# A change to a kernel

A Trainium2 kernel in raw Bass. Each change is traced through the code before it is run; then its result is given, and at the end why.

## The inputs

From the reference program:

~~~python
D_MODEL = 1024
BATCH = 1
SEQ = 512
DEPTH = 2
DEC_BATCH = 1
DEC_SEQ = 32
PAST_LEN = 512
CHUNK = 64
EPS = 1e-6
N_AB = (DEPTH + 1) // 2
N_C = DEPTH // 2
H_A = D_MODEL // 256
DK_A = 128
DV_A = 128
CONV_W = 4
A_QK = H_A * DK_A
A_V = H_A * DV_A
CONV_DIM = 2 * A_QK + A_V
H_B = D_MODEL // 256
HD_B = 128
B_W = H_B * HD_B
FOX_QBLK = 128
HQ_C = D_MODEL // 64
HKV_C = HQ_C // 4
G_C = HQ_C // HKV_C
HD_C = 64
WINDOW = 128
NB_C = WINDOW // CHUNK
H_X = 4
HD_X = 128
MEM_LEN = 256
D_FF = 4 * D_MODEL
AB_IN = CONV_DIM + A_V + 2 * H_A + 3 * B_W + H_B
AB_MIX = A_V + B_W
C_IN = (HQ_C + 2 * HKV_C) * HD_C
C_MIX = HQ_C * HD_C
kernel_name = 'hybrid_stream_gdn_fox_swa_step'
~~~

The reference program's inputs, by name, type and shape:

~~~text
x_prompt: float32 [1, 512, 1024]
mem_prompt: float32 [1, 256, 1024]
x_sample: float32 [1, 32, 1024]
state_gdn: float32 [1, 1, 4, 128, 128]
state_gdn_conv: float32 [1, 1, 3, 1536]
cache_fox_k: float32 [1, 1, 512, 4, 128]
cache_fox_v: float32 [1, 1, 512, 4, 128]
cache_fox_logf: float32 [1, 1, 512, 4]
cache_swa_k: float32 [1, 1, 128, 4, 64]
cache_swa_v: float32 [1, 1, 128, 4, 64]
cache_mem_k: float32 [2, 1, 256, 4, 128]
cache_mem_v: float32 [2, 1, 256, 4, 128]
g_mix: float32 [2, 1024]
w_in_ab: float32 [1, 1024, 3596]
conv_w_a: float32 [1, 4, 1536]
a_log_a: float32 [1, 4]
dt_bias_a: float32 [1, 4]
onorm_g_a: float32 [1, 128]
f_bias_b: float32 [1, 4]
w_out_ab: float32 [1, 1024, 1024]
w_in_c: float32 [1, 1024, 1536]
sinks_c: float32 [1, 16]
w_out_c: float32 [1, 1024, 1024]
g_mem: float32 [2, 1024]
w_xkv: float32 [2, 1024, 1024]
g_cross: float32 [2, 1024]
w_xq: float32 [2, 1024, 512]
w_xo: float32 [2, 512, 1024]
g_mlp: float32 [2, 1024]
w_up: float32 [2, 1024, 4096]
w_down: float32 [2, 4096, 1024]
g_final: float32 [1024]
~~~

## The kernel

This version passes the check below. Parts that the changes do not touch are left out, as marked.

~~~python
import concourse.bass as bass
from concourse import mybir
from contextlib import ExitStack
def build_program(nc, t):
    f32, f32r = mybir.dt.float32, mybir.dt.float32r
    ALU, ACT, AX = mybir.AluOpType, mybir.ActivationFunctionType, mybir.AxisListType
    D = t["x_prompt"].shape[2]
    NPT = t["x_prompt"].shape[1]
    NS = t["x_sample"].shape[1]
    N = NPT + NS
    HALF = N // 2
    KT = D // 128
    H = t["state_gdn"].shape[2]
    HD = 128
    NCONV = t["state_gdn_conv"].shape[3] // 128
    CW = t["conv_w_a"].shape[1]
    PAD = CW - 1
    CH = 64
    PAST = t["cache_fox_k"].shape[2]
# ... lines 20 to 24 left out
    NB = DFF // D
    TT = NPT // 128
    NTOK = TT + 1
    EPS = 1e-6
    BIG = 1e30
    TOK = [(j, 128 * j, 128) for j in range(TT)] + [(TT, NPT, NS)]
    UPAD = PAD + NPT + PAD + NS
    GATES = 3 * H
    LIN = {}
# ... lines 34 to 40 left out
    DRAINED = {}
    for name, panels, tpp in order:
        LIN[name] = (p, q, panels, tpp)
        DRAINED[name] = d
        p, q, d = p + panels, q + panels * tpp, d + panels * tpp // (2 if name[:3] == "mlp" else 1)
    PANELS = p
    def last_tile(name):
        return DRAINED[name] + LIN[name][2] * LIN[name][3]
# ... lines 49 to 55 left out
    with ctx:
        def sem(name):
            return ctx.enter_context(nc.semaphore(name))
        cursor = [(nc.sbuf_base + 31) // 32 * 32]
        def place(name, shape, dt=f32, at=None):
            size = 4
            for n in shape[1:]:
                size *= n
            size = (size + 31) // 32 * 32
            if at is None:
                at = cursor[0]
                cursor[0] += size
            return nc.alloc_sbuf_tensor_at(name, shape, dt, offset=at)
        x = place("x", [128, KT, N])
        xh_at = cursor[0]
        xh = place("xh", [128, KT, N], f32r)
        xl_at = cursor[0]
# ... lines 73 to 76 left out
        rstd = place("rstd", [128, N])
        acc_at = cursor[0]
        acc = place("acc", [128, N])
        sq_at = cursor[0]
        sq = place("sq", [128, 2, N])
        probs = place("probs", [128, 3, N], at=acc_at)
        ident = place("ident", [128, 128])
        ones = place("ones", [128, 128])
# ... lines 85 to 98 left out
        eps_col = place("eps_col", [128, 1])
# ... lines 100 to 107 left out
        ARENA = cursor[0]
        peak = [ARENA]
        def arena(*parts):
            out, at = [], ARENA
            for part in parts:
# ... lines 113 to 115 left out
                size = 4
# ... lines 117 to 123 left out
        (ua, z, vb_f, kb_f, qb_f, vb_n, nF, PT0) = arena(
            ("ua", [128, NCONV, UPAD]), ("z", [128, H, N]),
            ("vb_f", [128, H, N]), ("kb_f", [128, H, N]), ("qb_f", [128, H, N]),
            ("vb_n", [128, NTOK, H * HD]), ("nF", [128, H, N]),
            ("PT0", [128, 2, 5 * 128]))
        gates_at = peak[0] - 4 * 2 * 5 * 128
        size = 4 * KT * GATES
# ... lines 131 to 143 stand in the diff
            tt_ = place(name, shape, dt, at=after_gates[0])
            size = 4
# ... lines 146 to 153 left out
        peak[0] = max(peak[0], after_gates[0])
        gat = [ka_at]
        def gbuf(name, shape):
            b = place(name, shape, f32, at=gat[0])
            size = 4
# ... lines 159 to 166 left out
        AT, um, wT, qe, kd = [gbuf(n, [128, 2, H, 128]) for n in ("AT", "um", "wT", "qe", "kd")]
        S = gbuf("S", [128, 3, H, 128])
# ... lines 169 to 176 stand in the diff
            ("kc_rows", [128, HKV * HDC]), ("vc_rows", [128, HKV * HDC]), ("kcT", [128, 2, WIN]),
            ("PTC", [128, 2, 5 * 128]))
# ... lines 179 to 188 left out
        LP = ctx.enter_context(nc.psum_tensor("LP", [128, 4, 512], f32))
        MP = ctx.enter_context(nc.psum_tensor("MP", [128, 4, 512], f32))
# ... lines 191 to 200 left out
        product_done = sem("product_done")
        drained = sem("drained")
        x_loaded, par_loaded, mask_done = sem("x_loaded"), sem("par_loaded"), sem("mask_done")
        param_turned, param_ready = sem("param_turned"), sem("param_ready")
        x_turned, x_done = sem("x_turned"), sem("x_done")
        sq_ready, sq_used, xh_ready, xs_ready = sem("sq_ready"), sem("sq_used"), sem("xh_ready"), sem("xs_ready")
        stat_done, rstd_ready = sem("stat_done"), sem("rstd_ready")
        act_step, dve_step, pe_step = sem("act_step"), sem("dve_step"), sem("pe_step")
        stored = sem("stored")
# ... lines 210 to 216 stand in the diff
                                                           sem("oh_ready"), sem("ol_ready"))
        inv_pe, inv_act, inv_dve = [[sem(f"inv_{e}{half}") for half in range(2)] for e in ("pe", "act", "dve")]
        rec_pe, rec_act, rec_dve = sem("rec_pe"), sem("rec_act"), sem("rec_dve")
        row_pe, row_act, row_dve = sem("row_pe"), sem("row_act"), sem("row_dve")
        s_loaded = sem("s_loaded")
        mem_loaded, mem_act, mem_dve, mem_pe = sem("mem_loaded"), sem("mem_act"), sem("mem_dve"), sem("mem_pe")
        cx_loaded, cx_pe, cx_act = sem("cx_loaded"), sem("cx_pe"), sem("cx_act")
        cc_loaded, cc_pe, cc_act = sem("cc_loaded"), sem("cc_pe"), sem("cc_act")
        y_pe, y_act, y_dve = sem("y_pe"), sem("y_act"), sem("y_dve")
        arena_free = sem("arena_free")
        rows_pe, rows_act = sem("rows_pe"), sem("rows_act")
        head_sq, head_sum, head_ln, head_exp, head_mul = (sem("head_sq"), sem("head_sum"), sem("head_ln"),
# ... lines 229 to 235 stand in the diff
            GROUP[name] = (len(UNITS), len(units))
            UNITS.extend(units)
# ... lines 238 to 306 left out
        def delta_order(j):
# ... lines 308 to 321 left out
                if i >= 2 and (i - 2) % 4 == 0 or not main:
                    out, rec = out + rec[:1], rec[1:]
# ... lines 324 to 329 stand in the diff
                w, c0 = {"in_a": (t["w_in_ab"][0], 0), "in_b": (t["w_in_ab"][0], 16 * 128 + 2 * H),
                         "in_c": (t["w_in_c"][0], 0), "mem": (t["w_xkv"][l], 0), "xq": (t["w_xq"][l], 0),
                         "out": (t["w_out_ab"][0] if l == 0 else t["w_out_c"][0], 0)}[
                             name if name in ("in_a", "in_b", "in_c") else name[:-1]]
                v = w.rearrange("(k p) n -> p k n", p=128)
                return lambda i: v[:, :, bass.ds(c0 + 256 * i, 256)]
            v = t["w_xo"][l].rearrange("(k p) n -> p k n", p=128)
            return lambda i: v[:, :, bass.ds(512 * i, 512)]
        @block.sync
        def _(sp):
# ... lines 340 to 342 left out
            row = 0
# ... lines 344 to 357 left out
            def load(slot, source, kt, panel):
                if not (isinstance(panel, int) and panel < 2):
                    sp.wait_ge(w_lo, panel - 1)
                sp.dma_start(stage[slot][:, :].rearrange("p (k n) -> p k n", k=kt), source
                             ).then_inc(w_loaded[slot], 16)
# ... lines 363 to 366 left out
            def rest(name, kt=KT):
                p0, _, panels, _ = LIN[name]
                src = loads_of(name)
                if panels > 2:
                    with sp.Fori(1, panels // 2) as i:
                        load(0, src(2 * i), kt, p0 + 2 * i)
                        load(1, src(2 * i + 1), kt, p0 + 2 * i + 1)
            def product(name, kt=KT):
                first_pair(name, kt)
                rest(name, kt)
            def mlp(l):
                p0 = LIN[f"mlp{l}"][0]
# ... lines 379 to 400 left out
            sp.wait_ge(x_done, KT)
            w = t["w_in_ab"][0].rearrange("(k p) n -> p k n", p=128)
            sp.dma_start(w_gate[:, :, 0:2 * H], w[:, :, 16 * 128:16 * 128 + 2 * H]).then_inc(gate_in, 16)
            sp.dma_start(w_gate[:, :, 2 * H:3 * H], w[:, :, w.shape[2] - H:w.shape[2]]).then_inc(gate_in, 16)
# ... lines 405 to 423 stand in the diff
            sp.wait_ge(drained, DRAINED["in_c"] + 4)
            sp.dma_start(kc_rows[:, :], t["cache_swa_k"][0, 0].rearrange("p h d -> p (h d)")).then_inc(cc_loaded, 16)
            sp.dma_start(vc_rows[:, :], t["cache_swa_v"][0, 0].rearrange("p h d -> p (h d)")).then_inc(cc_loaded, 16)
            layer_end(1)
            sp.wait_ge(stored, 16 * STORES_TOTAL)
        @block.gpsimd
        def _(pool):
            n = [0]
            def step(inst):
                inst.then_inc(mask_done, 1)
                n[0] += 1
                pool.wait_ge(mask_done, n[0])
# ... lines 436 to 477 left out
        def _(pe):
# ... lines 479 to 490 left out
            TOKENS = ((0, HALF), (HALF, N))
            def pair(free, Pn, tpp, kt, halves, X, ready, after_first=None):
                for s in range(2):
                    pe.wait_ge(w_lo, Pn + s + 1)
                    for i in range(tpp):
                        tt_ = s * tpp + i
                        if free(tt_) is not None:
                            pe.wait_ge(*free(tt_))
                        tile(tt_ % 2, s, 128 * i, None, kt, halves, X, ready if tt_ == 0 else None
# ... lines 500 to 513 stand in the diff
                    if n:
                        pe.wait_ge(rstd_ready, n)
                    for half, (a, b) in enumerate(TOKENS):
                        mm = pe.matmul(MP[:, half, 0:HALF], ones[:, :], acc[:, a:b], start=True, stop=True)
# ... lines 518 to 524 stand in the diff
                    if u >= 2:
                        pe.wait_ge(ex_ready if UNITS[u - 2]["kind"] == "cross" else nm_ready, u - 1)
                    for g in range(U["G"]):
                        at = g * U["nk"]
# ... lines 529 to 533 left out
                def turn(u):
                    U = UNITS[u]
                    P, G_ = U["P"], U["G"]
# ... lines 537 to 539 left out
                    for g in range(G_):
                        at = g * U["nk"]
# ... lines 542 to 547 left out
                def values(u):
                    U = UNITS[u]
# ... lines 550 to 554 left out
                    for g in range(1 if shared else G_):
                        w = (G_ if shared else 1) * P
                        for c, (n, v) in enumerate(U["v"]):
                            at = (c * G_ + g) * P
# ... lines 559 to 562 left out
                for i in range(-1, count + 3):
                    if 2 <= i < count + 2:
                        turn(u0 + i - 2)
                    if i >= 3:
# ... lines 567 to 572 stand in the diff
            pe.transpose(MP[:, 1, 0:PAD * NCONV], conv_rows[:, :], ident[0:PAD * NCONV, 0:PAD * NCONV]
                         ).then_inc(param_turned, 1)
            pe.wait_ge(x_loaded, 16 * NTOK)
            for k in range(KT):
                if k >= 2:
                    pe.wait_ge(x_done, k - 1)
                for j, a, P in TOK:
                    mm = pe.transpose(LP[:, 2 * (k % 2) + j // TT, (a % NPT):(a % NPT) + P],
                                      x_rows[0:P, j, 128 * k:128 * k + 128], ident[0:P, 0:P])
# ... lines 582 to 621 stand in the diff
                    pe.wait_ge(ol_ready, GROUP["fox_p"][0] + GROUP["fox_p"][1])
                    pe.wait_ge(gate_in, 16 * 3)
                    pe.wait_ge(vpast_in, 16)
                for h in range(H):
# ... lines 626 to 629 left out
                    for j in range(nt):
# ... lines 631 to 636 left out
                        if j < TT:
                            mm = pe.matmul(LP[:, b, 128 * j:512], lf.to_broadcast([P, 128]),
                                           upper[0:P, 0:512 - 128 * j], start=(j == 0),
                                           stop=(j == TT - 1), skip_group_check=True)
                        if sample:
                            m = (ones[:, 0:NS] if j < TT else upper[0:NS, 0:NS])
# ... lines 643 to 670 stand in the diff
                nch = 2 if P == 128 else 1
# ... lines 672 to 686 left out
            def inverse(half, name, j):
                _, a, P = TOK[j]
# ... lines 689 to 772 left out
            for j in range(NTOK + 1):
                for what in delta_order(j):
# ... lines 775 to 777 left out
                        recurrence(what[1], j - 1)
# ... lines 779 to 785 stand in the diff
                for k in range(KT):
# ... lines 787 to 860 left out
        def _(act):
            n = [0]
            def step(inst):
                inst.then_inc(act_step, 1)
                n[0] += 1
            def settled():
                act.wait_ge(act_step, n[0])
            def store(dst, src):
                act.dma_start(dst, src).then_inc(stored, 16)
                STORES[0] += 1
            def split(s, need):
                act.wait_ge(w_loaded[s], need)
                act.copy(wh[s][:, :], stage[s][:, :]).then_inc(w_hi, 1)
# ... lines 874 to 877 left out
            def product(name):
                p0, t0, panels, tpp = LIN[name]
                with act.Fori(0, panels // 2) as i:
                    splits(p0, t0, tpp, i)
            def norm(n_, last=False):
                g = n_
                for k in range(KT):
# ... lines 885 to 888 left out
                    if not last:
                        act.activation(xh[:, k, :], x[:, k, :], ACT.Copy, scale=gain(g, k)).then_inc(xh_ready, 1)
            def make_rstd(n_, squared=False):
                act.wait_ge(stat_done, n_ + 1)
                src = MP[:, 0:2, 0:HALF]
                dst = rstd[:, :].rearrange("p (a n) -> p a n", a=2)
                step(act.activation(dst, src, ACT.Ln, bias=eps_col[:, :], scale=1.0 / D))
                settled()
                if squared:
# ... lines 898 to 904 stand in the diff
                    P, nk, s = U["P"], U["nk"], u % 2
                    act.wait_ge(nm_ready, u + 1)
                    for g in range(U["G"]):
                        at = slice(g * nk, (g + 1) * nk)
                        cross = U["kind"] == "cross"
                        inst = act.activation(probs[0:P, u % 3, at], LP[0:P, 2 * s, at] if cross else probs[0:P, u % 3, at],
                                              ACT.Exp, bias=nm[0:P, s, g:g + 1], scale=U["scale"] if cross else 1.0,
                                              accum_out=rs[0:P, s, g:g + 1])
                    if U["kind"] == "swa":
                        inst = act.activation(es[0:P, s, :], es[0:P, s, :], ACT.Exp)
                    inst.then_inc(ex_ready, 1)
                def pt(u):
                    U = UNITS[u]
                    s, w = u % 2, U["P"] * U["G"]
                    act.wait_ge(tr_ready, u + 1)
                    if u >= 2:
                        act.wait_ge(o_ready, u - 1)
                    full = sum(n_ == 128 for n_, _ in U["v"])
                    inst = act.copy(U["PT"][:, s, 0:full * w], MP[:, s, 0:full * w])
                    if full < len(U["v"]):
                        rows = U["v"][-1][0]
                        inst = act.copy(U["PT"][0:rows, s, full * w:full * w + w], MP[0:rows, s, full * w:full * w + w])
                    inst.then_inc(pt_ready, 1)
                def high(u):
                    U = UNITS[u]
                    act.wait_ge(o_ready, u + 1)
                    act.copy(U["hi"], out_bank(U, u)).then_inc(oh_ready, 1)
                for i in range(count + 3):
                    if 2 <= i < count + 2:
                        pt(u0 + i - 2)
                    if i < count:
# ... lines 936 to 941 stand in the diff
            act.wait_ge(param_ready, 1)
            norm(0)
            split(0, 16)
            split(1, 16)
            make_rstd(0)
# ... lines 947 to 953 stand in the diff
            act.wait_ge(gate_dve, 4)
            act.activation(Gb[:, :, :], Gb[:, :, :], ACT.Exp).then_inc(gate_act, 1)
            act.activation(gate_par[:, 0, :], gate_par[:, 0, :], ACT.Exp).then_inc(gate_act, 1)
            act.wait_ge(gate_act, 5)
            act.activation(Gb[:, :, :], Gb[:, :, :], ACT.Ln, bias=one_col[:, :]).then_inc(gate_act, 1)
            act.wait_ge(gate_dve, GATE_LOGF)
            act.activation(Gb[:, :, 0:H], Gb[:, :, 0:H], ACT.Exp, scale=-1.0).then_inc(gate_act, 1)
# ... lines 961 to 982 stand in the diff
                    b = 2 * (h % 2)
                    inst = act.activation(nF[:, h, 0:512], LP[:, b, 0:512], ACT.Copy, scale=-1.0)
# ... lines 985 to 1029 stand in the diff
                nch, par = (2 if P == 128 else 1), j % 2
                act.wait_ge(row_pe, j + 1)
                act.activation(qe[:, par, :, 0:P], MP[:, 0, 0:H * P].rearrange("p (h n) -> p h n", h=H), ACT.Exp)
# ... lines 1033 to 1036 left out
            def inverse(half, name, j):
                _, a, P = TOK[j]
# ... lines 1039 to 1045 left out
                if name == "gram":
                    act.wait_ge(row_act, j + 1)
                    for i in range(2):
                        inst = act.activation(dec[0:P, h0 + i, 0:P], LP[0:P, b0, i * P:i * P + P], ACT.Exp,
                                              bias=gsm[0:P, par, h0 + i:h0 + i + 1])
                elif name == "turns":
                    act.copy(kn[0:P, hs, :], two_heads(b0, 0, 128))
                    for i in range(2):
                        act.activation(vbt[0:P, h0 + i, :], LP[0:P, b0, 256 + 128 * i:384 + 128 * i], ACT.Copy,
                                       scale=Gb[0:P, j, h0 + i:h0 + i + 1])
# ... lines 1056 to 1181 left out
        def _(dve):
            n = [0]
            def step(inst):
                inst.then_inc(dve_step, 1)
                n[0] += 1
                return n[0]
# ... lines 1188 to 1206 left out
            def banks(T):
                s = T % 2
                return LP[:, 2 * s:2 * s + 2, 0:HALF]
            def two(v):
                return v.rearrange("p (a n) -> p a n", a=2)
            def residual_product(name):
                _, t0, panels, tpp = LIN[name]
                with dve.Fori(0, KT // 4) as i:
                    for m in range(4):
                        dve.wait_ge(product_done, t0 + 4 * i + m + 1)
                        dst = x[:, bass.ds(4 * i + m, 1), :].rearrange("p o (a n) -> p (o a) n", a=2)
# ... lines 1218 to 1224 stand in the diff
                    P, nk, s, G_, kind = U["P"], U["nk"], u % 2, U["G"], U["kind"]
                    buf = probs[0:P, u % 3, 0:G_ * nk]
# ... lines 1227 to 1235 left out
                        dve.tensor_scalar(nm[0:P, s, :], nm[0:P, s, :], U["scale"], None, ALU.mult
                                          ).then_inc(nm_ready, 1)
# ... lines 1238 to 1265 left out
                def normed(u):
                    U = UNITS[u]
# ... lines 1268 to 1280 left out
                def low(u):
                    U = UNITS[u]
# ... lines 1283 to 1285 left out
                for i in range(count + 4):
                    turns = ([scored(u0 + i)] if i < count else []) + ([normed(u0 + i - 1)] if 1 <= i <= count else [])
                    while turns:
# ... lines 1289 to 1294 stand in the diff
            step(dve.tensor_scalar(neg_sinks[:, :], sinks[:, :], -1.0, None, ALU.mult))
            for m, w in ((dist_p, 256), (dist_s, WIN + NS)):
# ... lines 1297 to 1309 left out
            dve.tensor_copy(ua[:, :, PAD + NPT:PAD + NPT + PAD].rearrange("p f i -> p i f"),
                            MP[:, 1, 0:PAD * NCONV].rearrange("p (i f) -> p i f", i=PAD)).then_inc(param_ready, 1)
            norm(0)
            dve.wait_ge(gate_act, 1)
            dve.tensor_tensor(wgl[:, :, :], w_gate[:, :, :], wgh[:, :, :].bitcast(f32), ALU.subtract
# ... lines 1315 to 1321 stand in the diff
                    row = ua[:, bass.ds(4 * i + m, 1), :].rearrange("p o n -> p (o n)")
                    dve.tensor_tensor(row[:, PAD:PAD + HALF], LP[:, b, 0:HALF], rstd[:, 0:HALF], ALU.mult)
                    dve.tensor_tensor(row[:, PAD + HALF:PAD + NPT], LP[:, b + 1, 0:NPT - HALF], rstd[:, HALF:NPT],
# ... lines 1325 to 1341 stand in the diff
                return gate_par[:, i:i + 1, :].to_broadcast([128, NTOK, H])
            step(dve.tensor_tensor(G[:, :, H:2 * H], G[:, :, H:2 * H], bc(1), ALU.add))
# ... lines 1344 to 1353 left out
            dve.wait_ge(gate_act, 6)
# ... lines 1355 to 1357 left out
            step(dve.tensor_tensor(Gb[:, :, H:2 * H], Ga[:, :, H:2 * H], bc(0), ALU.mult))
# ... lines 1359 to 1370 stand in the diff
                for i in range(CW):
                    if i == 0:
                        dve.tensor_scalar(b, ua[:, f, 0:NPT], conv_w(0, f), None, ALU.mult)
                        inst = dve.tensor_scalar(e, ua[:, f, PAD + NPT:PAD + NPT + NS], conv_w(0, f), None, ALU.mult)
                    else:
                        dve.wait_ge(conv_dve, 2 + CW * f + i)
                        dve.scalar_tensor_tensor(out=b, in0=ua[:, f, i:i + NPT], scalar=conv_w(i, f), in1=b,
                                                 op0=ALU.mult, op1=ALU.add)
# ... lines 1379 to 1389 stand in the diff
                _, a, P = TOK[j]
# ... lines 1391 to 1395 left out
            def inverse(half, name, j):
                _, a, P = TOK[j]
# ... lines 1398 to 1561 left out
def kernel(**inputs):
# ... lines 1563 to 1573 left out
    _, np_, d = s["x_prompt"]
    ns = s["x_sample"][1]
    _, _, h, dk, dv = s["state_gdn"]
    cw, cdim = s["state_gdn_conv"][2:]
    win, hkv, hdc = s["cache_swa_k"][2:]
    depth, _, mem, hx, hdx = s["cache_mem_k"]
# ... lines 1580 to 1587 left out
    for name, shape in outs:
        t[f"o_{name}"] = nc.dram_tensor(f"o_{name}", shape, _mybir.dt.float32, kind="ExternalOutput").ap()
# ... lines 1590 to 1592 left out
~~~

## The check

Each version is built for the chip and then run in the instruction-level simulator with its race detector on. The run must end, and the outputs must be finite and agree with the reference within bounds. A version can fail by a data race, a semaphore race, a deadlock, NaN or inf, wrong values, a read of memory that it has not written, or a refusal by the build. The simulator fills memory that was never written with NaN and refuses most reads of bytes that still belong to an earlier tile.

## Change 1, to the kernel above

~~~diff
--- before.py
+++ after.py
@@ -131,13 +131,18 @@
         w_gate = place("w_gate", [128, KT, GATES], at=gates_at)
         wgh = place("wgh", [128, KT, GATES], f32r, at=gates_at + size)
         wgl = place("wgl", [128, KT, GATES], f32r, at=gates_at + 2 * size)
-        k_out = place("k_out", [128, 2, H * HD], at=sq_at)
+        k_out = place("k_out", [128, TT, H * HD], at=peak[0] - 4 * (2 * 5 * 128 + H * N))
+        conv_new = place("conv_new", [128, 2, PAD, NCONV], at=gates_at + 3 * size)
+        conv_newT = place("conv_newT", [2 * NCONV * PAD, 128], at=gates_at + 3 * size + 512)
         gT = place("gT", [GATES, N], at=acc_at)
         at = ARENA + 4 * (NCONV * UPAD + H * N)
         at = (at + 31) // 32 * 32
         ka_at = at
         kpT = place("kpT", [128, H, PAST], at=xh_at)
+        kp_rows = place("kp_rows", [128, PAST // 128, H * HD], at=xh_at + 4 * H * PAST)
         vp_n = place("vp_n", [128, PAST // 128, H * HD], at=xl_at)
+        k_out_s = place("k_out_s", [NS, H * HD], at=peak[0])
+        head_squares = place("head_squares", [128, N], at=peak[0] + 4 * H * HD)
         gates_start = peak[0] + 4 * 2 * N
         after_gates = [gates_start]
         def more(name, shape, dt=f32):
@@ -169,8 +174,6 @@
         gsm = gbuf("gsm", [128, 2, 16])
         eg = gbuf("eg", [128, 2, 2, H])
         assert gat[0] <= gates_start
-        conv_new = place("conv_new", [128, 2, PAD, NCONV], at=xl_at)
-        conv_newT = place("conv_newT", [2 * NCONV * PAD, 128], at=xl_at + 1024)
         (q_c, k_c, v_c, v_cn, kc_out, kc_rows, vc_rows, kcT, PTC) = arena(
             ("q_c", [128, 8, N]), ("k_c", [128, 2, N]), ("v_c", [128, 2, N]),
             ("v_cn", [128, NTOK, HKV * HDC]), ("kc_out", [128, 2, HKV * HDC]),
@@ -210,7 +213,7 @@
         relu_ready, hh_ready, hsq_ready, h_ready, down_mul = (sem("relu_ready"), sem("hh_ready"),
                                                               sem("hsq_ready"), sem("h_ready"), sem("down_mul"))
         gate_pe, gate_act, gate_dve = sem("gate_pe"), sem("gate_act"), sem("gate_dve")
-        conv_act, conv_dve, conv_pe = sem("conv_act"), sem("conv_dve"), sem("conv_pe")
+        conv_act, conv_dve = sem("conv_act"), sem("conv_dve")
         turn_pe, turn_act = sem("turn_pe"), sem("turn_act")
         sc_ready, nm_ready, ex_ready, p_ready = sem("sc_ready"), sem("nm_ready"), sem("ex_ready"), sem("p_ready")
         tr_ready, pt_ready, o_ready, oh_ready, ol_ready = (sem("tr_ready"), sem("pt_ready"), sem("o_ready"),
@@ -229,7 +232,7 @@
                                                           sem("head_exp"), sem("head_mul"))
         head_y, head_hi = sem("head_y"), sem("head_hi")
         gate_in, vpast_in = sem("gate_in"), sem("vpast_in")
-        kpast_in = [sem(f"kpast_in{s}") for s in range(2)]
+        kpast_in, conv_turned, conv_out = sem("kpast_in"), sem("conv_turned"), sem("conv_out")
         s_zero, low_done = sem("s_zero"), sem("low_done")
         UNITS, GROUP = [], {}
         def group(name, units):
@@ -324,6 +327,7 @@
             return out + rec
         STORES = [0]
         block = ctx.enter_context(nc.Block())
+        IN_B = (2, 3, 4, 5, 0, 1)
         def loads_of(name):
             l = int(name[-1]) if name[-1].isdigit() else 0
             if name in ("in_a", "in_b", "in_c", "mem0", "mem1", "xq0", "xq1", "out0", "out1"):
@@ -405,19 +409,15 @@
             sp.dma_start(lf_past[:, :, :], t["cache_fox_logf"][0, 0].rearrange("(c p) h -> p c h", p=128)
                          ).then_inc(gate_in, 16)
             rest("in_a")
-            product("in_b")
+            p0 = LIN["in_b"][0]
+            src = loads_of("in_b")
+            for i, panel in enumerate(IN_B):
+                load(i % 2, src(panel), KT, p0 + i)
             first_pair("out0")
-            sp.wait_ge(gate_pe, 1)
-            sp.dma_start(vp_n[:, :, :],
-                         t["cache_fox_v"][0, 0].rearrange("(c p) h d -> p c (h d)", p=128)).then_inc(vpast_in, 16)
-            for c in range(PAST // 128):
-                if c >= 2:
-                    sp.wait_ge(turn_pe, NTOK + c - 1)
-                else:
-                    sp.wait_ge(turn_act, NTOK + 1)
-                sp.dma_start(k_out[:, c % 2, :],
-                             t["cache_fox_k"][0, 0, 128 * c:128 * c + 128].rearrange("p h d -> p (h d)")
-                             ).then_inc(kpast_in[c % 2], 16)
+            sp.wait_ge(product_done, LIN["out0"][1])
+            for dst, src_, signal in ((kp_rows, "cache_fox_k", kpast_in), (vp_n, "cache_fox_v", vpast_in)):
+                sp.dma_start(dst[:, :, :], t[src_][0, 0].rearrange("(c p) h d -> p c (h d)", p=128)
+                             ).then_inc(signal, 16)
             layer_end(0)
             product("in_c")
             first_pair("out1")
@@ -500,14 +500,19 @@
                              ).then_inc(product_done, 1)
                         if tt_ == 0 and after_first is not None:
                             after_first()
-            def product(name, X, ready, kt=KT, halves=TOKENS, after_first=None):
-                p0, _, panels, tpp = LIN[name]
-                d0 = DRAINED[name]
-                pair(lambda n_: (drained, d0 + n_ - 1) if d0 + n_ >= 2 else None, p0, tpp, kt, halves, X, ready,
-                     after_first)
+            def one_pair(name, i, X, ready=None, kt=KT, halves=TOKENS, after_first=None):
+                p0, _, _, tpp = LIN[name]
+                d0 = DRAINED[name] + 2 * tpp * i
+                pair(lambda n_: (drained, d0 + n_ - 1) if not isinstance(d0, int) or d0 + n_ >= 2 else None,
+                     p0 + 2 * i, tpp, kt, halves, X, ready, after_first)
+            def rest(name, X, kt=KT, halves=TOKENS):
+                panels = LIN[name][2]
                 if panels > 2:
                     with pe.Fori(1, panels // 2) as i:
-                        pair(lambda n_: (drained, d0 + 2 * tpp * i + n_ - 1), p0 + 2 * i, tpp, kt, halves, X, None)
+                        one_pair(name, i, X, None, kt, halves)
+            def product(name, X, ready, kt=KT, halves=TOKENS, after_first=None):
+                one_pair(name, 0, X, ready, kt, halves, after_first)
+                rest(name, X, kt, halves)
             def stat(n):
                 def go():
                     pe.wait_ge(sq_used, KT * (n + 1))
@@ -518,7 +523,7 @@
                     mm.then_inc(stat_done, 1)
                 return go
             XS = (xh, xl)
-            def attention(name):
+            def attention(name, also=lambda i: None):
                 u0, count = GROUP[name]
                 def scores(u):
                     U = UNITS[u]
@@ -567,6 +572,7 @@
                         values(u0 + i - 3)
                     if i + 1 < count:
                         scores(u0 + i + 1)
+                    also(i)
             pe.wait_ge(mask_done, MASKS)
             pe.wait_ge(par_loaded, 16 * 16)
             pe.transpose(MP[:, 0, 0:NROW], par_rows[:, :], ident[0:NROW, 0:NROW])
@@ -582,40 +588,39 @@
                 mm.then_inc(x_turned, 1)
             pe.wait_ge(x_done, KT)
             pe.wait_ge(param_ready, 2)
-            product("in_a", XS, (xs_ready, 0), after_first=stat(0))
-            product("in_b", XS, None)
+            one_pair("in_a", 0, XS, (xs_ready, 0), after_first=stat(0))
             pe.wait_ge(gate_act, 1)
             pe.wait_ge(gate_dve, 1)
-            pe.wait_ge(drained, last_tile("in_b"))
+            pe.wait_ge(rstd_ready, 1)
             for k in range(KT):
                 for n_, (w, X) in enumerate(((wgh, xh), (wgh, xl), (wgl, xh))):
                     for half, (a, b) in enumerate(TOKENS):
                         mm = pe.matmul(MP[0:GATES, half, 0:HALF], w[:, k, :], X[:, k, a:b],
                                        start=(k == 0 and n_ == 0), stop=(k == KT - 1 and n_ == 2))
             mm.then_inc(gate_pe, 1)
+            rest("in_a", XS)
             pe.wait_ge(gate_dve, 2)
             for j, a, P in TOK:
                 mm = pe.transpose(MP[0:P, 2, GATES * j:GATES * j + GATES], gT[:, a:a + P], ident[0:GATES, 0:GATES])
             mm.then_inc(gate_pe, 1)
+            def turned(n_, P, source):
+                if n_ >= 4:
+                    pe.wait_ge(turn_act, n_ - 3)
+                for h in range(H):
+                    mm = pe.transpose(MP[0:P, n_ % 4, 128 * h:128 * h + 128], source(h), ident[:, :])
+                mm.then_inc(turn_pe, 1)
+            one_pair("in_b", 0, XS)
+            pe.wait_ge(conv_dve, 1)
+            pe.transpose(MP[0:2 * NCONV * PAD, 3, 0:128], conv_new[:, :, :, :].rearrange("p a i f -> p (a i f)"),
+                         ident[:, :]).then_inc(conv_turned, 1)
+            one_pair("in_b", 1, XS)
+            pe.wait_ge(gate_act, 3)
+            pe.wait_ge(conv_out, 1)
             for j, a, P in TOK:
-                if j >= 2:
-                    pe.wait_ge(turn_act, j - 1)
-                for h in range(H):
-                    pe.transpose(LP[0:P, 2 * (j % 2), 128 * h:128 * h + 128], kb_f[:, h, a:a + P], ident[:, :])
-                for h in range(H):
-                    mm = pe.transpose(LP[0:P, 2 * (j % 2) + 1, 128 * h:128 * h + 128], vb_f[:, h, a:a + P],
-                                      ident[:, :])
-                mm.then_inc(turn_pe, 1)
-            pe.wait_ge(turn_act, NTOK + 1)
-            for c in range(PAST // 128):
-                pe.wait_ge(kpast_in[c % 2], 16 * (c // 2 + 1))
-                if c >= 2:
-                    pe.wait_ge(turn_act, NTOK + 1 + c - 1)
-                for h in range(H):
-                    mm = pe.transpose(LP[:, c % 2, 128 * h:128 * h + 128], k_out[:, c % 2, 128 * h:128 * h + 128],
-                                      ident[:, :])
-                mm.then_inc(turn_pe, 1)
-            pe.wait_ge(turn_act, NTOK + 1 + PAST // 128)
+                turned(j, P, lambda h: kb_f[:, h, a:a + P])
+            one_pair("in_b", 2, XS)
+            for j, a, P in TOK:
+                turned(NTOK + j, P, lambda h: vb_f[:, h, a:a + P])
             def forget_rows(sample):
                 pe.wait_ge(gate_dve, GATE_LOGF)
                 if sample:
@@ -643,28 +648,32 @@
                             mm = pe.matmul(LP[:, b + 1, 0:NS], lf.to_broadcast([P, 128]), m,
                                            start=(j == 0), stop=(j == TT), skip_group_check=True)
                     mm.then_inc(rows_pe, 1)
+            pe.wait_ge(drained, last_tile("in_b"))
             forget_rows(False)
+            pe.wait_ge(kpast_in, 16)
+            for c in range(PAST // 128):
+                turned(2 * NTOK + c, 128, lambda h: kp_rows[:, c, 128 * h:128 * h + 128])
+            pe.wait_ge(turn_act, 2 * NTOK + PAST // 128)
             pe.wait_ge(rows_act, H)
-            attention("fox_p")
+            def delta_sums(i):
+                if i < 0 or i % 2 == 0 or i // 2 >= 2 * H:
+                    return
+                f = i // 2
+                pe.wait_ge(head_sq, f + 1)
+                if f:
+                    pe.wait_ge(head_ln, f)
+                for half, (a, b) in enumerate(TOKENS):
+                    mm = pe.matmul(LP[:, 1 + 2 * half, 0:HALF], ones[:, :], head_squares[:, a:b],
+                                   start=True, stop=True)
+                mm.then_inc(head_sum, 1)
+            attention("fox_p", delta_sums)
+            pe.wait_ge(head_ln, 2 * H)
             forget_rows(True)
             pe.wait_ge(rows_act, 2 * H)
             attention("fox_s")
             pe.wait_ge(ol_ready, GROUP["fox_s"][0] + GROUP["fox_s"][1])
-            def head_sums(first, count):
-                for f in range(first, first + count):
-                    pe.wait_ge(head_sq, f + 1)
-                    if f >= 2:
-                        pe.wait_ge(head_mul, f - 1)
-                    for half, (a, b) in enumerate(TOKENS):
-                        mm = pe.matmul(LP[:, 2 * (f % 2) + half, 0:HALF], ones[:, :], sq[:, f % 2, a:b],
-                                       start=True, stop=True)
-                    mm.then_inc(head_sum, 1)
-            head_sums(0, 2 * H)
-            pe.wait_ge(conv_dve, 1)
-            pe.transpose(MP[0:2 * NCONV * PAD, 0, 0:128], conv_new[:, :, :, :].rearrange("p a i f -> p (a i f)"),
-                         ident[:, :]).then_inc(conv_pe, 1)
             pe.wait_ge(head_mul, 2 * H)
-            pe.wait_ge(conv_act, 2 + NCONV + 1)
+            pe.wait_ge(conv_act, 2 + NCONV)
             pe.wait_ge(gate_act, 7)
             def rows(j):
                 _, a, P = TOK[j]
@@ -779,7 +788,14 @@
                     else:
                         inverse(*what, j)
             pe.wait_ge(rec_act, NTOK)
-            head_sums(2 * H, H)
+            for f in range(2 * H, 3 * H):
+                pe.wait_ge(head_sq, f + 1)
+                if f >= 2 * H + 2:
+                    pe.wait_ge(head_mul, f - 1)
+                for half, (a, b) in enumerate(TOKENS):
+                    mm = pe.matmul(MP[:, 2 * (f % 2) + half, 0:HALF], ones[:, :], sq[:, f % 2, a:b],
+                                   start=True, stop=True)
+                mm.then_inc(head_sum, 1)
             pe.wait_ge(low_done, H)
             def layer_end(l):
                 product(f"out{l}", XS, None)
@@ -898,7 +914,7 @@
                     act.activation(rstd[:, :], rstd[:, :], ACT.Exp, scale=-1.0).then_inc(rstd_ready, 1)
                 else:
                     act.activation(rstd[:, :], rstd[:, :], ACT.Exp, scale=-0.5).then_inc(rstd_ready, 1)
-            def attention(name):
+            def attention(name, also=lambda i: None):
                 u0, count = GROUP[name]
                 def exps(u):
                     U = UNITS[u]
@@ -936,6 +952,7 @@
                         exps(u0 + i)
                     if i >= 3:
                         high(u0 + i - 3)
+                    also(i)
             act.preload_act_table_set("natural_log_exp_and_others")
             act.wait_ge(param_turned, 1)
             act.copy(cols[:, :], MP[:, 0, 0:NROW]).then_inc(param_ready, 1)
@@ -947,7 +964,6 @@
             act.wait_ge(gate_in, 16 * 3)
             act.copy(wgh[:, :, :], w_gate[:, :, :]).then_inc(gate_act, 1)
             product("in_a")
-            product("in_b")
             act.wait_ge(gate_pe, 2)
             act.copy(G[:, 0:TT, :].rearrange("p j c -> p (j c)"), MP[:, 2, 0:GATES * TT]).then_inc(gate_act, 1)
             act.copy(G[0:NS, TT, :], MP[0:NS, 2, GATES * TT:GATES * NTOK]).then_inc(gate_act, 1)
@@ -961,22 +977,38 @@
             act.wait_ge(gate_dve, GATE_LOGF)
             store(t["o_p_fox_logf"][0, 0].rearrange("(j p) h -> p j h", p=128), G[:, 0:TT, 2 * H:3 * H])
             store(t["o_s_fox_logf"][0, 0], G[0:NS, TT, 2 * H:3 * H])
+            act.wait_ge(conv_dve, 2)
+            act.preload_act_table_set("silu_and_others")
+            act.activation(z[:, :, :], z[:, :, :], ACT.Silu).then_inc(conv_act, 2)
+            p0, t0, _, _ = LIN["in_b"]
+            for T in range(NCONV):
+                if T % 2:
+                    act.wait_ge(product_done, t0 + T + 1)
+                    split(T // 2 % 2, 16 * ((p0 + T // 2) // 2 + 2))
+                if T == 7:
+                    for j, a, P in TOK:
+                        row = k_out[:, j, :] if j < TT else k_out_s[:, :]
+                        act.wait_ge(turn_pe, j + 1)
+                        act.copy(row, MP[0:P, j % 4, :]).then_inc(turn_act, 1)
+                    for j, a, P in TOK:
+                        row = k_out[:, j, :] if j < TT else k_out_s[:, :]
+                        act.wait_ge(turn_act, j + 1)
+                        dst = t["o_p_fox_k"][0, 0, a:a + P] if j < TT else t["o_s_fox_k"][0, 0]
+                        store(dst.rearrange("p h d -> p (h d)"), row)
+                act.wait_ge(conv_dve, 2 + CW * (T + 1))
+                act.activation(ua[:, T, 0:N], sq[:, T % 2, :], ACT.Silu).then_inc(conv_act, 1)
+                if T == 4:
+                    act.wait_ge(conv_turned, 1)
+                    act.copy(conv_newT[:, :], MP[0:2 * NCONV * PAD, 3, 0:128]).then_inc(conv_out, 1)
+                    act.wait_ge(conv_out, 1)
+                    R = NCONV * PAD
+                    for s, o in ((0, "o_p_gdn_conv"), (1, "o_s_gdn_conv")):
+                        store(t[o][0, 0].rearrange("i (f p) -> (i f) p", p=128), conv_newT[R * s:R * s + R, :])
+            act.wait_ge(conv_act, 2 + NCONV)
+            act.preload_act_table_set("natural_log_exp_and_others")
             for j, a, P in TOK:
-                act.wait_ge(turn_pe, j + 1)
-                if j >= 2:
-                    act.wait_ge(stored, 16 * STORES[0])
-                step(act.copy(k_out[0:P, j % 2, :], LP[0:P, 2 * (j % 2), :]))
-                act.copy(vb_n[0:P, j, :], LP[0:P, 2 * (j % 2) + 1, :]).then_inc(turn_act, 1)
-                act.wait_ge(turn_act, j + 1)
-                for nm_, src in (("k", k_out[0:P, j % 2, :]), ("v", vb_n[0:P, j, :])):
-                    dst = t[f"o_p_fox_{nm_}"][0, 0, a:a + P] if j < TT else t[f"o_s_fox_{nm_}"][0, 0]
-                    store(dst.rearrange("p h d -> p (h d)"), src)
-            act.wait_ge(stored, 16 * STORES[0])
-            act.nop().then_inc(turn_act, 1)
-            for c in range(PAST // 128):
-                act.wait_ge(turn_pe, NTOK + c + 1)
-                act.copy(kpT[:, :, 128 * c:128 * c + 128].rearrange("p h n -> p h n"),
-                         LP[:, c % 2, :].rearrange("p (h n) -> p h n", h=H)).then_inc(turn_act, 1)
+                act.wait_ge(turn_pe, NTOK + j + 1)
+                act.copy(vb_n[0:P, j, :], MP[0:P, (NTOK + j) % 4, :]).then_inc(turn_act, 1)
             def forget_rows(sample):
                 for h in range(H):
                     act.wait_ge(rows_pe, (H if sample else 0) + h + 1)
@@ -985,45 +1017,52 @@
                     if sample:
                         inst = act.activation(nF[:, h, 512:N], LP[:, b + 1, 0:NS], ACT.Copy, scale=-1.0)
                     inst.then_inc(rows_act, 1)
+            act.wait_ge(stored, 16 * STORES[0])
             forget_rows(False)
-            attention("fox_p")
+            for c in range(PAST // 128):
+                act.wait_ge(turn_pe, 2 * NTOK + c + 1)
+                act.copy(kpT[:, :, 128 * c:128 * c + 128],
+                         MP[:, (2 * NTOK + c) % 4, :].rearrange("p (h n) -> p h n", h=H)).then_inc(turn_act, 1)
+            act.wait_ge(turn_act, 2 * NTOK)
+            for j, a, P in TOK:
+                dst = t["o_p_fox_v"][0, 0, a:a + P] if j < TT else t["o_s_fox_v"][0, 0]
+                store(dst.rearrange("p h d -> p (h d)"), vb_n[0:P, j, :])
+            def delta_rstds(i):
+                f = i // 2
+                if i % 2 or f > 2 * H:
+                    return
+                if f:
+                    act.wait_ge(head_sum, f)
+                    if f >= 2:
+                        act.wait_ge(head_mul, f - 1)
+                    else:
+                        act.wait_ge(drained, last_tile("in_b"))
+                    act.activation(rstd[:, 0:HALF], LP[:, 1, 0:HALF], ACT.Ln, bias=eps_col[:, :])
+                    act.activation(rstd[:, HALF:N], LP[:, 3, 0:HALF], ACT.Ln, bias=eps_col[:, :]
+                                   ).then_inc(head_ln, 1)
+                    act.wait_ge(head_ln, f)
+                    act.activation(rstd[:, :], rstd[:, :], ACT.Exp, scale=-0.5).then_inc(head_exp, 1)
+                if f < 2 * H:
+                    act.activation(head_squares[:, :], ua[:, f, 0:N], ACT.Square).then_inc(head_sq, 1)
+            attention("fox_p", delta_rstds)
             act.wait_ge(ol_ready, sum(GROUP["fox_p"]))
             forget_rows(True)
             attention("fox_s")
-            act.wait_ge(conv_dve, 2)
-            act.preload_act_table_set("silu_and_others")
-            act.activation(z[:, :, :], z[:, :, :], ACT.Silu).then_inc(conv_act, 2)
-            for f in range(NCONV):
-                act.wait_ge(conv_dve, 2 + CW * (f + 1))
-                act.activation(ua[:, f, 0:N], sq[:, f % 2, :], ACT.Silu).then_inc(conv_act, 1)
-            act.wait_ge(conv_act, 2 + NCONV)
-            act.preload_act_table_set("natural_log_exp_and_others")
             def head_square(f, src):
-                if f >= 2:
+                if f >= 2 * H + 2:
                     act.wait_ge(head_sum, f - 1)
                 act.activation(sq[:, f % 2, :], src, ACT.Square).then_inc(head_sq, 1)
             def head_rstd(f, scale):
                 act.wait_ge(head_sum, f + 1)
-                if f >= 2:
-                    act.wait_ge(head_mul, f - 1)
+                act.wait_ge(head_mul, max(f - 1, 2 * H))
                 buf = (rstd, acc)[f % 2]
                 act.activation(buf[:, :].rearrange("p (a n) -> p a n", a=2),
-                               LP[:, 2 * (f % 2):2 * (f % 2) + 2, 0:HALF], ACT.Ln, bias=eps_col[:, :], scale=scale
+                               MP[:, 2 * (f % 2):2 * (f % 2) + 2, 0:HALF], ACT.Ln, bias=eps_col[:, :], scale=scale
                                ).then_inc(head_ln, 1)
                 act.wait_ge(head_ln, f + 1)
                 act.activation(buf[:, :], buf[:, :], ACT.Exp, scale=-0.5).then_inc(head_exp, 1)
-            for f in range(2 * H + 1):
-                if f < 2 * H:
-                    head_square(f, ua[:, f, 0:N])
-                if f:
-                    head_rstd(f - 1, 1.0)
-            act.wait_ge(conv_pe, 1)
-            act.copy(conv_newT[:, :], MP[0:2 * NCONV * PAD, 0, 0:128]).then_inc(conv_act, 1)
-            act.wait_ge(conv_act, 2 + NCONV + 1)
-            R = NCONV * PAD
-            for s, o in ((0, "o_p_gdn_conv"), (1, "o_s_gdn_conv")):
-                store(t[o][0, 0].rearrange("i (f p) -> (i f) p", p=128), conv_newT[R * s:R * s + R, :])
             act.wait_ge(ol_ready, sum(GROUP["fox_s"]))
+            act.wait_ge(stored, 16 * STORES[0])
             act.dma_start(S[:, 2, :, :], t["state_gdn"][0, 0].rearrange("h k v -> k h v")).then_inc(s_loaded, 16)
             def rows(j):
                 _, a, P = TOK[j]
@@ -1218,7 +1257,7 @@
                         dve.tensor_tensor(dst, banks(m), dst, ALU.add).then_inc(x_done, 1)
                         dve.wait_ge(x_done, NORM_BASE[RES[name]] + 4 * i + m + 1)
                         dve.nop().then_inc(drained, 1)
-            def attention(name):
+            def attention(name, also=lambda i: None):
                 u0, count = GROUP[name]
                 def scored(u):
                     U = UNITS[u]
@@ -1289,6 +1328,7 @@
                         turns = [g for g in turns if next(g, "end") != "end"]
                     if i >= 4:
                         low(u0 + i - 4)
+                    also(i)
             step(dve.memset(one_col[:, :], 1.0))
             dve.wait_ge(mask_done, MASKS)
             dve.wait_ge(par_loaded, 16 * 16)
@@ -1315,7 +1355,7 @@
                               ).then_inc(gate_dve, 1)
             dve.wait_ge(rstd_ready, 1)
             ta = LIN["in_a"][1]
-            with dve.Fori(0, NCONV // 4) as i:
+            def four_conv_rows(i):
                 for m in range(4):
                     dve.wait_ge(product_done, ta + 4 * i + m + 1)
                     b = 2 * (m % 2)
@@ -1325,17 +1365,15 @@
                                       ALU.mult)
                     dve.tensor_tensor(row[:, 2 * PAD + NPT:UPAD], LP[:, b + 1, NPT - HALF:HALF], rstd[:, NPT:N],
                                       ALU.mult).then_inc(drained, 1)
+            four_conv_rows(0)
+            dve.wait_ge(gate_pe, 1)
+            dve.tensor_tensor(two(gT[:, :]), MP[0:GATES, 0:2, 0:HALF], two(rstd[0:GATES, :]), ALU.mult
+                              ).then_inc(gate_dve, 1)
+            with dve.Fori(1, NCONV // 4) as i:
+                four_conv_rows(i)
             for m in range(H):
                 dve.wait_ge(product_done, ta + NCONV + m + 1)
                 dve.tensor_tensor(two(z[:, m, :]), banks(m), two(rstd[:, :]), ALU.mult).then_inc(drained, 1)
-            tb = LIN["in_b"][1]
-            for n_, dst in enumerate((qb_f, kb_f, vb_f)):
-                for m in range(H):
-                    dve.wait_ge(product_done, tb + H * n_ + m + 1)
-                    dve.tensor_tensor(two(dst[:, m, :]), banks(m), two(rstd[:, :]), ALU.mult).then_inc(drained, 1)
-            dve.wait_ge(gate_pe, 1)
-            dve.tensor_tensor(two(gT[:, :]), MP[0:GATES, 0:2, 0:HALF], two(rstd[0:GATES, :]), ALU.mult
-                              ).then_inc(gate_dve, 1)
             dve.wait_ge(gate_act, 3)
             dve.wait_ge(par_loaded, 16 * 16)
             def bc(i):
@@ -1359,12 +1397,14 @@
             settled()
             step(dve.tensor_scalar(Gb[:, :, H:2 * H], Gb[:, :, H:2 * H], -1.0, None, ALU.mult))
             dve.tensor_copy(Gb[:, :, 0:H], Ga[:, :, 0:H]).then_inc(gate_dve, 2)
-            attention("fox_p")
-            attention("fox_s")
             dve.tensor_copy(conv_new[:, 0, :, :], ua[:, :, NPT:NPT + PAD].rearrange("p f i -> p i f"))
             dve.tensor_copy(conv_new[:, 1, :, :], ua[:, :, UPAD - PAD:UPAD].rearrange("p f i -> p i f")
                             ).then_inc(conv_dve, 2)
+            tb = LIN["in_b"][1]
             for f in range(NCONV):
+                dve.wait_ge(product_done, tb + f + 1)
+                dve.tensor_tensor(two((kb_f, vb_f, qb_f)[f // H][:, f % H, :]), banks(f), two(rstd[:, :]), ALU.mult
+                                  ).then_inc(drained, 1)
                 if f >= 2:
                     dve.wait_ge(conv_act, 2 + f - 1)
                 b, e = sq[:, f % 2, 0:NPT], sq[:, f % 2, NPT:N]
@@ -1379,11 +1419,15 @@
                         inst = dve.scalar_tensor_tensor(out=e, in0=ua[:, f, PAD + NPT + i:PAD + NPT + i + NS],
                                                         scalar=conv_w(i, f), in1=e, op0=ALU.mult, op1=ALU.add)
                     inst.then_inc(conv_dve, 1)
-            for f in range(2 * H):
-                dve.wait_ge(head_exp, f + 1)
-                dve.scalar_tensor_tensor(out=ua[:, f, 0:N], in0=ua[:, f, 0:N], scalar=HD ** -0.5 if f < H else 1.0,
-                                         in1=(rstd, acc)[f % 2][:, :], op0=ALU.mult, op1=ALU.mult
-                                         ).then_inc(head_mul, 1)
+            def delta_scales(i):
+                f = (i - 3) // 2
+                if i % 2 and 0 <= f < 2 * H:
+                    dve.wait_ge(head_exp, f + 1)
+                    dve.scalar_tensor_tensor(out=ua[:, f, 0:N], in0=ua[:, f, 0:N], in1=rstd[:, :],
+                                             scalar=HD ** -0.5 if f < H else 1.0, op0=ALU.mult, op1=ALU.mult
+                                             ).then_inc(head_mul, 1)
+            attention("fox_p", delta_scales)
+            attention("fox_s")
             dve.wait_ge(gate_act, 7)
             dve.memset(S[:, 0, :, :], 0.0).then_inc(s_zero, 1)
             def rows(j):
~~~

### Trace

1. Hunks in order.
- Placement: `k_out` becomes `[128, TT, H * HD]` over nF; `conv_new`/`conv_newT` go behind the gate weights; `kp_rows` goes in xh; `k_out_s` and `head_squares` go at the arena's end.
- Semaphores: `conv_pe` removed; `kpast_in` single; `conv_turned`, `conv_out` new.
- SP: in_b panels in order `IN_B = (2, 3, 4, 5, 0, 1)`; past K and V are two DMAs after in_b.
- PE: `one_pair`/`rest`; gate product moved after the first in_a pair; K, V, conv and past-K turns in MP banks; head sums inside fox_p on LP banks 1 and 3; last head sums in MP.
- ACT: conv Silu, splits, copies and stores interleaved with in_b; `delta_rstds` inside fox_p.
- DVE: first four conv rows, gT, the rest; conv fused with the in_b drains; `delta_scales` inside fox_p.

2. Sizes: NPT=512, NS=32, N=544, HALF=272, KT=8, H=4, NCONV=12, TT=4, NTOK=5, GATES=12. nF is 4·544·4 = 8704 bytes, PT0 5120. `peak[0] - 4*(1280 + H*N)` is therefore nF's start, and `k_out` needs 8192, inside nF. Gate weights take 3·384 = 1152 bytes of PT0; `conv_new` 288 bytes ends at 1440; `conv_newT` at 1664 ends at 2176, below 5120. `k_out_s` takes 2048 and `head_squares` 2176: 4224, below `gates_start` at 4352. No overlap among live buffers.

3. Does nF or PT0 get written while k or conv stores still read? ACT has `act.wait_ge(stored, 16 * STORES[0])` immediately before `forget_rows(False)`, and both sets of stores are already counted. PT0 is written by ACT later still. That line closes both.

4. Gate product. MP banks 0 and 1 hold the stat sums; `pe.wait_ge(rstd_ready, 1)` follows ACT's read of them. DVE finishes `four_conv_rows(0)`, exactly tiles 0..3 of the pair (2 panels × 2), then waits `gate_pe` 1 and writes gT over acc. PE read acc in stat before the gate matmuls, and matmuls complete in order. The loops then run panels pairs 1..3 on PE and rows 4..11 on DVE, then z. Counts agree.

5. Panel order. Source panels 2,3 are k, 4,5 are v, 0,1 are q; DVE writes `(kb_f, vb_f, qb_f)[f // H]`. They match. ACT's T=1 split needs `16*(p0//2+2)`: the loads in slot 0 up to panel p0+2 number p0/2+2 for even p0. T=3 gives slot 1 with the same count; T=11 gives slot 1 and panel p0+7, the second of out0. The initial two come from the end of `product("in_a")`, whose `splits` body is left out.

6. Can the in_b interleave lock? First trip: DVE f=0 drains tile 0, runs the conv and raises conv_dve to 6; ACT T=0 answers. f=2 drains before waiting conv_act 3. PE then does the conv transpose, which needs conv_dve 1 (raised to 2 before tile 0). Pair 1 needs the T=1 and T=3 splits, both before ACT's waits on `conv_turned` at T=4. ACT's T=4 waits conv_dve 22, so product tile 4 in pair 1, which has started. At T=7 the split of panel 5 comes before the wait for K turns; PE reaches them after pair 1, with `conv_out` raised at T=4. Last trip: f=11 waits conv_act 12, given by T=9. Every wait has an earlier supplier.

7. Bank reuse. K turns n=0..4 use banks 0,1,2,3,0; n=4 waits turn_act 1. Bank 2 is guarded by gate_act 3, bank 3 by conv_out, banks 0/1 by the earlier wait on gate_dve 2. V n=5..9 uses 1,2,3,0,1, each after turn_act n−3. Past K n=10..13 uses 2,3,0,1. Totals reach 14, which is PE's wait. For kb_f, tile 7's wait on drained covers tile 5, so all of k is written; for vb_f, pair 2 covers tile 9.

8. `kp_rows` lies at xh+8192..16384. Who still reads xh? SP waits `product_done` to out0's first tile number, so every in_b matmul is done, and the gate product came earlier. ACT's high writes come after copies that waited turn_pe 14, so the rows were read. PE waits `kpast_in` 16 before reading, and fox_s's V waits `vpast_in`.

9. conv data in sq, probs over acc and sq. DVE writes probs only after sc_ready; PE's scores wait turn_act 14, which ACT gives after conv_act 14. No race there. The squares read ua behind that same wait.

10. Delta norms in fox_p, taking 16 units (its group line is left out). PE odd i=1..15 give f=0..7; ACT even i=0..16 square f and normalise f−1; DVE odd i=3..17 give f=0..7. At ACT i=2: head_sum 1 comes from PE i=1, then Ln, Exp and square 1. PE i=3 needs head_sq 2 and head_ln 1, both from ACT i=2. DVE i=3 needs head_exp 1, from ACT i=2. ACT i=4 needs head_sum 2 (PE i=3) and head_mul 1 (DVE i=3); PE's turn(2) at i=4 needs DVE's normed(2), which runs before DVE's scale at i=3. The pattern repeats, and f=7 ends at DVE i=17 of 0..19. No cycle.

11. Their banks: prompt scores take `LP[.., 2*s, ..]`, banks 0 and 2, with at most 512 columns; sums take 1 and 3. PE rewrites these after head_ln f. rstd is rewritten after head_mul f−1, and first after the in_b drains. Sample rows that use b+1 wait head_ln 8. The output bank's definition is left out; PT turns are in MP.

12. V stores read vb_n and, apart from SP's final wait, are awaited only on ACT after fox_s. Could DVE's `memset(S[:, 0])` hit vb_n first? gbuf starts at vb_f, so vb_n is bytes 26112..36352, while five 4096-byte buffers and the omitted ones come before S. S's exact offset is left out; gates_start lies 4352 bytes past the arena, which suggests the chain runs near 50 KB, placing S past vb_n. No printed line shows an overlap.

13. Last head sums move to MP after `rec_act` NTOK; f=10 waits head_mul 9, so bank pairs are free, and ACT's `max(f - 1, 2 * H)` guards rstd and acc. Whether DVE still reads MP from the last recurrence is left out.

14. Removed `conv_pe` and the third conv_act increment: PE's wait fell from 15 to 14 to match. Store count stays 5+5+2, so the final total holds.

15. Forecast: no fault follows from printed lines. Riskiest new access is the LP 1/3 sums beside fox_p, closed by `pe.wait_ge(head_ln, f)` and `act.wait_ge(head_mul, f - 1)`. The residual doubt is a data race through S or MP in the omitted lines. A pass is expected.

Verdict before the run: it passes the check (chance of passing: 70 in 100).

### Result

The version passed the check.

## Why change 1 passed

A near version failed with a data race:

~~~text
RaceCondition: Single-core race (core 0)
WRITE(AT_122) without proper synchronization with prior op READ(vb_n_93) that updates stored to 160, but this WRITE only waited on stored >= 144. The prior op is SDMA packets on HWDGE queue of Activation (qActDynamicHW) engines 0,1,2,3,4,5,6,7,8,9,10,11,12,13,14,15 (#9 on engine 0).
Prior Instruction I-10056 : ACT DMACopy wait:S[turn_act]>=10 out=[dt.float32@o_p_fox_v_set:[[512, 128], [1, 512]]] in=[dt.float32@vb_n_93_set:[[2560, 128], [1, 512]]] queue=qActDynamicHW mode=Copy oob_is_err=True cce_op=AluOpType.bypass single_packet=False ant_dge_precooked=True  update:S[stored]+=16
[cut]
~~~

From that version to this one:

~~~diff
--- before.py
+++ after.py
@@ -1038,6 +1038,7 @@
                     else:
                         act.wait_ge(drained, last_tile("in_b"))
-                    act.activation(rstd[:, :].rearrange("p (a n) -> p a n", a=2), LP[:, 1:4:2, 0:HALF], ACT.Ln,
-                                   bias=eps_col[:, :]).then_inc(head_ln, 1)
+                    act.activation(rstd[:, 0:HALF], LP[:, 1, 0:HALF], ACT.Ln, bias=eps_col[:, :])
+                    act.activation(rstd[:, HALF:N], LP[:, 3, 0:HALF], ACT.Ln, bias=eps_col[:, :]
+                                   ).then_inc(head_ln, 1)
                     act.wait_ge(head_ln, f)
                     act.activation(rstd[:, :], rstd[:, :], ACT.Exp, scale=-0.5).then_inc(head_exp, 1)
@@ -1062,4 +1063,5 @@
                 act.activation(buf[:, :], buf[:, :], ACT.Exp, scale=-0.5).then_inc(head_exp, 1)
             act.wait_ge(ol_ready, sum(GROUP["fox_s"]))
+            act.wait_ge(stored, 16 * STORES[0])
             act.dma_start(S[:, 2, :, :], t["state_gdn"][0, 0].rearrange("h k v -> k h v")).then_inc(s_loaded, 16)
             def rows(j):
~~~

The riskiest place is the move of the V stores. ACT now issues five of them from `vb_n` after `act.wait_ge(turn_act, 2 * NTOK)`, and the attention passes run while they drain. `vb_n` is later reused: the message names `AT_122` as overwriting bytes that the read of `vb_n_93` covers. So the `gbuf` chain reaches into `vb_n`, although the lines that fix AT's offset are left out.

Count the stores: two of log-forget, five of K, two of conv state make nine, 144. ACT's wait before `forget_rows(False)` covers those only. The V stores raise the count from 144 to 224, the first of them to 160. The near version had no later wait on `stored` ahead of AT's write, so that write inherited `stored >= 144` while the first V store, the one to `o_p_fox_v`, updates `stored` to 160: a read by DMA and a write with nothing between them.

Here `act.wait_ge(stored, 16 * STORES[0])` stands after `ol_ready` for fox_s, with `STORES[0]` at 14, before ACT starts the recurrence rows. ACT's gram step waits `row_act`, so the chain that leads to AT likely starts behind it; AT's own writer is left out. The rule, from the message, is that a write over a DMA's source must be synchronized with the DMA's read, here by the DMA's full count; the DMA page likewise gives the completion semaphore as the ordering.

On a chip. No chip run of this version is shown, and a pass in the simulator leaves that open.

The trace in hindsight. Step 12 came closest: it found that the V stores "are awaited only on ACT after fox_s", but asked only whether S could hit `vb_n`. The buffer that the message shows doing so is AT, placed 20480 bytes before S. Since AT overlaps `vb_n` (26112 to 36352 past `vb_f`), it starts above 22016, and S above 42496, clear of `vb_n`; that settles step 12's doubt. Step 15 named the LP sums as riskiest, not the `stored` wait. The pass settles the MP doubt of step 13 for the simulator. Steps 8, 10, 11 and 13 rested on left-out lines (`high`'s target, 16 units, output bank, recurrence).

To carry over. When output stores are moved later and their source buffer shares bytes with a later buffer, count the stores at each wait on their semaphore and check that one covering the last store precedes every overlapping write.
